# A change to a kernel

A Trainium2 kernel in raw Bass. Each change is traced through the code before it is run; then its result is given, and at the end why.

## The inputs

From the reference program:

~~~python
D_MODEL = 1024
BATCH = 1
SEQ = 1024
DEPTH = 2
CHUNK = 64
CONV_WIDTH = 512
CONV_GROUPS = 8
CONV_K = 3
RWKV_WIDTH = 512
RWKV_HEAD = 64
RWKV_HEADS = RWKV_WIDTH // RWKV_HEAD
D_DECAY_LORA = 64
D_AAA_LORA = 64
D_GATE_LORA = 128
A_COLS = 3 * CONV_WIDTH
RWKV_COLS = 3 * RWKV_WIDTH + D_DECAY_LORA + D_AAA_LORA + D_GATE_LORA
EVEN_IN_COLS = A_COLS + RWKV_COLS
EVEN_MIX_WIDTH = CONV_WIDTH + RWKV_WIDTH
N_HEADS = 16
N_KV_HEADS = 2
GROUP = N_HEADS // N_KV_HEADS
HEAD_DIM = 64
WINDOW = 128
WINDOW_CHUNKS = WINDOW // CHUNK
BAND = WINDOW_CHUNKS * CHUNK
QKV_COLS = (N_HEADS + 2 * N_KV_HEADS) * HEAD_DIM
D_FF = 4 * D_MODEL
EPS = 1e-6
LNX_EPS = 64e-5
NEG_INF = -1e30
N_EVEN = (DEPTH + 1) // 2
N_ODD = DEPTH // 2
kernel_name = "hybrid_conv_rwkv7_swa_sink_encoder"
_drawn_inputs = setup_inputs
def setup_inputs(seed: int = 0) -> dict:
    key = jax.random.key(seed)
    ks = jax.random.split(key, 32)
    nrm = lambda k, shape, scale: jax.random.normal(k, shape, jnp.float32) * scale
    d = D_MODEL
    return {
        "x": nrm(ks[0], (BATCH, SEQ, d), 1.0),
        "norm_mix": 1.0 + nrm(ks[1], (DEPTH, d), 0.02),
        "norm_mlp": 1.0 + nrm(ks[2], (DEPTH, d), 0.02),
        "mlp_up": nrm(ks[3], (DEPTH, d, D_FF), d ** -0.5),
        "mlp_down": nrm(ks[4], (DEPTH, D_FF, d), D_FF ** -0.5),
        "w_in_ab": nrm(ks[5], (N_EVEN, d, EVEN_IN_COLS), d ** -0.5),
        "conv_w": nrm(ks[6], (N_EVEN, CONV_K, CONV_WIDTH), CONV_K ** -0.5),
        "shift_mu": jax.random.uniform(ks[7], (N_EVEN, RWKV_COLS), jnp.float32),
        "w0": jax.random.uniform(ks[8], (N_EVEN, RWKV_WIDTH), jnp.float32, -3.0, 1.0),
        "w_decay2": nrm(ks[9], (N_EVEN, D_DECAY_LORA, RWKV_WIDTH), 0.5 * D_DECAY_LORA ** -0.5),
        "a0": nrm(ks[10], (N_EVEN, RWKV_WIDTH), 0.1),
        "w_aaa2": nrm(ks[11], (N_EVEN, D_AAA_LORA, RWKV_WIDTH), 0.5 * D_AAA_LORA ** -0.5),
        "w_gate2": nrm(ks[12], (N_EVEN, D_GATE_LORA, RWKV_WIDTH), D_GATE_LORA ** -0.5),
        "k_k": 0.85 + nrm(ks[13], (N_EVEN, RWKV_WIDTH), 0.05),
        "k_a": 1.0 + nrm(ks[14], (N_EVEN, RWKV_WIDTH), 0.05),
        "r_k": nrm(ks[15], (N_EVEN, RWKV_HEADS, RWKV_HEAD), 0.1),
        "lnx_w": 1.0 + nrm(ks[16], (N_EVEN, RWKV_WIDTH), 0.02),
        "lnx_b": nrm(ks[17], (N_EVEN, RWKV_WIDTH), 0.02),
        "w_out_ab": nrm(ks[18], (N_EVEN, EVEN_MIX_WIDTH, d), EVEN_MIX_WIDTH ** -0.5),
        "w_qkv": nrm(ks[19], (N_ODD, d, QKV_COLS), d ** -0.5),
        "q_gain": 1.0 + nrm(ks[20], (N_ODD, HEAD_DIM), 0.02),
        "k_gain": 1.0 + nrm(ks[21], (N_ODD, HEAD_DIM), 0.02),
        "sinks": nrm(ks[22], (N_ODD, N_HEADS), 0.5),
        "w_o": nrm(ks[23], (N_ODD, N_HEADS * HEAD_DIM, d), (N_HEADS * HEAD_DIM) ** -0.5),
    }
def setup_inputs(seed=0):
    import zlib
    import numpy as np
    out = dict(_drawn_inputs(seed))
    spreads = {}
    factors = {'w_decay2': 3.162,
     'a0': 3.376,
     'k_k': 8.0,
     'k_a': 3.184,
     'lnx_w': 8.0,
     'lnx_b': 8.0,
     'q_gain': 8.0,
     'k_gain': 8.0,
     'sinks': 4.662}
    for name, (base, spread) in spreads.items():
        noise = np.random.default_rng([zlib.crc32(name.encode()), seed]).standard_normal(out[name].shape)
        drawn = base * np.exp(spread * noise) if base else spread * noise
        out[name] = __import__('jax').numpy.asarray(drawn.astype(out[name].dtype))
    for name, factor in factors.items():
        out[name] = (out[name] * factor).astype(out[name].dtype)
    return out
~~~

## The kernel

This version passes the check below. Parts that the changes do not touch are left out, as marked.

~~~python
from contextlib import ExitStack
import numpy as np
import concourse.bass as bass
from concourse import mybir
from concourse.alu_op_type import AluOpType as ALU
ACT = mybir.ActivationFunctionType
AXX = mybir.AxisListType.X
F32 = mybir.dt.float32
F32R = mybir.dt.float32r
P = 128
D = 1024
S = 1024
KD = D // P
HALF = 512
NT = S // P
RH = 64
# ... lines 17 to 21 left out
NQ, NKV = 16, 2
WIN = 192
GF = 4
NG = 4096 // P // GF
C_ID, C_BLK, C_ONE, C_MU, C_MX, C_M0, C_RST, C_DIST = 0, 128, 256, 384, 640, 1408, 1536, 2048
C_END = C_DIST + 2 * WIN
V_MIX, V_MLP, V_MU, V_W0, V_A0, V_KK, V_KA, V_RK, V_LW, V_LB, V_CW, V_QG, V_KG = (
# ... lines 29 to 36 left out
def shape_constants():
# ... lines 38 to 51 left out
    key = np.arange(WIN)[None, :]
    dist = np.abs(row - key + RH).astype(np.float32)
    seen = (key // RH == row // RH) | (key // RH == row // RH + 1)
    c[:, C_DIST:C_DIST + WIN] = np.where(seen, dist, np.float32(1e34))
    first = seen & (key >= RH)
    c[:, C_DIST + WIN:C_END] = np.where(first, dist, np.float32(1e34))
    return c
def hybrid_trunk(nc, x, norm_mix, norm_mlp, mlp_up, mlp_down, w_in_ab, conv_w, shift_mu, w0,
# ... lines 60 to 63 left out
    def at(name, shape, kb, dt=F32):
        return nc.alloc_sbuf_tensor_at(name, [P] + shape, dt, offset=base + int(kb * 1024))
    X = at("residual", [KD, S], 0)
# ... lines 67 to 73 left out
    RKV = at("rkv", [12, S], 120)
    WA = at("decay_aaa_in", [S], 168)
    GL = at("gate_in", [S], 172)
    ST0 = at("stage0", [S + 4], 176)
    ST1 = at("stage1", [S + 4], 180.25)
    ST2 = at("stage2", [S + 4], 184.5)
    CON = at("constants", [C_END], 189)
# ... lines 81 to 86 stand in the diff
    XT8 = at("x_tile", [2, 8, P], 32)
    VROW = at("vector_rows", [P], 48)
    AR = at("a_r_dec", [2, 4, 2, P], 32)
    BK = at("b_k_dec", [2, 2, 4, P], 40)
    VC = at("v_chunk", [2, 4, P], 48)
    BON = at("bonus", [2, 4, P], 52)
    G1M = at("decay_in_mask", [2, 4, P], 56)
# ... lines 94 to 100 left out
    YL = at("y_level", [8, P], 176)
    XL = at("x_level", [8, P], 180)
    SS = at("state", [4, P], 184)
    SP_ = at("state_in", [4, P], 186)
    NV = at("nv_part", [4 * P], 104)
    UU = at("u_part", [4 * P], 106)
    T0, T1, T2, T3, T4 = (at(f"prep_t{n}", [4, P], 108 + 2 * n) for n in range(5))
# ... lines 108 to 119 stand in the diff
    PTA = at("probs_t_a", [NQ, P], 74)
    PTB = at("probs_t_b", [NQ, P], 82)
    STA = at("softmax_stats", [2, 6, NQ], 90)
    with ExitStack() as ctx:
        PS = ctx.enter_context(nc.psum_tensor("ps", [P, 8, HALF], F32))
        def sem(name):
            return ctx.enter_context(nc.semaphore(name))
        w_load = [sem("w_load0"), sem("w_load1")]
        w_hi, w_lo = sem("w_hi_done"), sem("w_lo_done")
        acc_done = sem("acc_done")
        acc_free = [sem("acc_free0"), sem("acc_free1")]
        h_tmp, h_hi, h_lo = sem("h_tmp"), sem("h_hi_done"), sem("h_lo_done")
        const_in, x_in = sem("const_in"), [sem("x_in0"), sem("x_in1")]
        vec_t, vec_ok, eps_set = sem("vectors_transposed"), sem("vectors_ready"), sem("eps_set")
        pads_zero, conv_zero, shift_zero = sem("attn_pads_zero"), sem("conv_zero"), sem("shift_zero")
        x_tr, x_ev = sem("x_transposed"), sem("x_evacuated")
        block = ctx.enter_context(nc.Block())
        seq = {"act": sem("act_waited"), "pool": sem("pool_waited"), "dve": sem("dve_waited")}
        def waited(engine, name):
            engine.sem_inc(seq[name], 1)
        ident = CON[:, C_ID:C_ID + P]
        blk = CON[:, C_BLK:C_BLK + P]
        ones = CON[:, C_ONE:C_ONE + P]
        def vb(row, n=4, m=P):
            return VT[:, row:row + n].unsqueeze(2).to_broadcast([P, n, m])
        def over(ap, n):
            return ap.unsqueeze(1).to_broadcast([P, n, ap.shape[1]])
        def acc(a_slot, half=None):
            return (PS[:, 2 * a_slot:2 * a_slot + 2, :] if half is None
                    else PS[:, 2 * a_slot + half, :])
# ... lines 150 to 160 left out
        def split_hi(act, slot, n, need):
            act.wait_ge(w_load[slot], 16 * n + 16)
            act.wait_ge(acc_done, need)
            nc.scalar.copy(WH[:, slot], WR[:, slot]).then_inc(w_hi, 1)
        def split_lo(dve, slot, u):
            dve.wait_ge(w_hi, u + 1)
            nc.vector.tensor_tensor(WL[:, slot], WR[:, slot], WH[:, slot].bitcast(F32),
                                    ALU.subtract).then_inc(w_lo, 1)
        def load_stage(sp, name, src, units):
            u0, _ = STAGE[name]
            with sp.Fori(0, units // 2) as i:
                for j in range(2):
                    load_unit(sp, j, u0 + 2 * i + j, src[:, :, bass.ds((2 * i + j) * P, P)])
        def load_mlp(sp, l):
            u0, _ = STAGE[f"mlp{l}"]
            with sp.Fori(0, NG) as g:
                for j in range(4):
                    load_unit(sp, j % 2, u0 + 8 * g + j, wup[l][:, :, bass.ds(g * 512 + j * P, P)])
                for d in range(4):
                    src = wdn[l][bass.ds(g, 1)].rearrange("a p k n -> p (a k) n")
                    load_unit(sp, d % 2, u0 + 8 * g + 4 + d, src[:, :, 256 * d:256 * d + 256], k=4)
        def product(t, slot, a_slot, a_half, u, nk, step, off, xh, xl, ready=None, order=None,
# ... lines 183 to 187 left out
            for n, k in enumerate(order):
                if ready is not None:
# ... lines 190 to 192 left out
                for ww, xx in ((w_h, xh), (w_h, xl), (w_l, xh)):
                    first, last = n == 0 and ww is w_h and xx is xh, n == nk - 1 and ww is w_l
                    for half in range(2):
                        m = nc.tensor.matmul(acc(a_slot, half), ww,
                                             xx[:, k, half * HALF:(half + 1) * HALF],
                                             start=first, stop=last)
            m.then_inc(acc_done, 1)
        def dense_pe(t, name, units, order=None, loops=None):
            u0, a0_ = STAGE[name]
            fill = H_FILL[name]
            with t.Fori(0, units // 2) as i:
# ... lines 204 to 206 left out
        act_lo = sem("mlp_lo_done")
        def mlp_pe(t, l):
            u0, a0_ = STAGE[f"mlp{l}"]
            with t.Fori(0, NG) as g:
# ... lines 211 to 218 left out
        sq_done, ss_add, ss_done = sem("squared"), sem("squares_added"), sem("sum_over_features")
        rms_done, rinv_done = sem("rms_done"), sem("rms_inverted")
        NORMS = {"in": 0, "mlp0": 1, "qkv": 2, "mlp1": 3}
        def residual_done(engine, name):
            if name == "in":
                engine.wait_ge(x_ev, 2 + NT)
            else:
                engine.wait_ge(acc_free[1], (STAGE[name][1] if name in STAGE else A_END) // 2 + 1)
        def norm_act(act, name):
# ... lines 228 to 236 left out
            nc.scalar.activation(ST2[:, 0:S], PS[:, 4:6, :].rearrange("p b n -> p (b n)"), ACT.Sqrt,
                                 bias=VT[:, 90:91], scale=1.0 / D).then_inc(rms_done, 1)
            for k in range(KD):
                act.wait_ge(h_tmp, 8 * n + k + 1)
                nc.scalar.copy(Hh[:, k], (ST0, ST1)[k % 2][:, 0:S]).then_inc(h_hi, 1)
        def norm_dve(dve, name, row):
            n, f = NORMS[name], H_FILL[name]
            for k in range(1, KD):
# ... lines 245 to 247 left out
                nc.vector.tensor_tensor(ST2[:, 0:S], ST2[:, 0:S], (ST0, ST1)[k % 2][:, 0:S],
                                        ALU.add).then_inc(ss_add, 1)
            dve.wait_ge(rms_done, n + 1)
            nc.vector.reciprocal(ST2[:, 0:S], ST2[:, 0:S]).then_inc(rinv_done, 1)
            dve.wait_ge(rinv_done, n + 1)
            for k in range(KD):
# ... lines 254 to 256 left out
                nc.vector.scalar_tensor_tensor(tmp[:, 0:S], X[:, k], VT[:, row + k:row + k + 1],
                                               ST2[:, 0:S], ALU.mult, ALU.mult).then_inc(h_tmp, 1)
# ... lines 259 to 261 left out
        def h_lo_split(dve, f, k, src, pos=None):
            pos = k if pos is None else pos
            dve.wait_ge(h_hi, 8 * f + pos + 1)
            nc.vector.tensor_tensor(Hl[:, k], src, Hh[:, k].bitcast(F32), ALU.subtract).then_inc(h_lo, 1)
        def norm_pe(t, name):
            n = NORMS[name]
            t.wait_ge(ss_add, 7 * n + 7)
            for half in range(2):
# ... lines 270 to 272 left out
        relu_sq, act_hi = sem("relu_squared"), sem("mlp_hi_done")
        def mlp_act(act, l, g, last=False):
# ... lines 275 to 277 left out
            for j in range(8):
                if not (last and j == 7):
                    split_hi(act, (j + 1) % 2, u0 // 2 + 4 * g + (j + 1) // 2, need[j + 1])
                if j < 4:
# ... lines 282 to 285 left out
                    nc.scalar.copy(ACh[:, j], ST1[:, 0:S]).then_inc(act_hi, 1)
        def mlp_dve(dve, l, g, last=False):
            u0, a0_ = STAGE[f"mlp{l}"]
            ag, n = a0_ + 12 * g, 4 * NG * l + 4 * g
            for j in range(8):
                if not (last and j == 7):
                    split_lo(dve, (j + 1) % 2, u0 + 8 * g + j + 1)
                if j < 4:
                    dve.wait_ge(acc_free[j % 2], a0_ // 2 + 6 * g + j // 2 + 2)
                    nc.vector.tensor_tensor(ST1[:, 0:S], ST0[:, 0:S], ST0[:, 0:S], ALU.mult).then_inc(relu_sq, 1)
                    dve.wait_ge(act_hi, n + j + 1)
                    nc.vector.tensor_tensor(ACl[:, j], ST1[:, 0:S], ACh[:, j].bitcast(F32),
                                            ALU.subtract).then_inc(act_lo, 1)
# ... lines 299 to 308 left out
        def residual_dve(dve, name, units):
            u0, a0_ = STAGE[name]
            with dve.Fori(0, units // 2) as i:
                for j in range(2):
# ... lines 313 to 315 left out
                    nc.vector.tensor_tensor(xk, xk, acc2(j).unsqueeze(1), ALU.add).then_inc(acc_free[j], 1)
        conv_step, conv_done, ya_out = sem("conv_step"), sem("conv_done"), sem("ya_out")
        gl_free = sem("conv_output_left")
        shift_diff, shift_done = sem("shift_diff"), sem("shift_done")
        lora_act = sem("lora_inputs_activated")
# ... lines 321 to 341 left out
        def shift_copy(act, n, slot, a):
# ... lines 343 to 345 left out
            nc.scalar.copy((ST0, ST1)[slot][:, 1:S + 1], acc2(slot)).then_inc(acc_free[slot], 1)
        def in_dve(dve):
# ... lines 348 to 350 left out
            with dve.Fori(0, 2) as i:
                for q in range(2):
# ... lines 353 to 359 left out
                    nc.vector.tensor_tensor(cu[:, 2:S + 2], ST1[:, 0:S], WA[:, :], ALU.mult).then_inc(conv_step, 1)
                    dve.wait_ge(conv_step, 4 * g + 1)
                    dve.wait_ge(gl_free, g + 1)
                    nc.vector.tensor_scalar(GL[:, :], cu[:, 2:S + 2], w[2], None, ALU.mult).then_inc(conv_step, 1)
                    for n in (1, 0):
                        dve.wait_ge(conv_step, 4 * g + 3 - n)
                        nc.vector.scalar_tensor_tensor(GL[:, :], cu[:, n:S + n], w[n], GL[:, :], ALU.mult,
                                                       ALU.add).then_inc(conv_step, 1)
                    dve.wait_ge(conv_step, 4 * g + 4)
                    nc.vector.tensor_tensor(GL[:, :], GL[:, :], ST0[:, 0:S], ALU.mult).then_inc(conv_done, 1)
# ... lines 370 to 381 left out
        def shift(dve, n, slot, half, dst):
            st = (ST0, ST1)[slot]
            dve.wait_ge(acc_free[slot], half + 2)
# ... lines 385 to 390 left out
        class Track:
            def __init__(self, name, steps):
                self.sem, self.steps, self.next = sem(name), steps, 0
            def done(self, instruction, step):
                assert self.steps[self.next] == step, (self.steps[self.next], step)
                self.next = (self.next + 1) % len(self.steps)
                instruction.then_inc(self.sem, 1)
            def wait(self, engine, chunk, step):
                engine.wait_ge(self.sem, len(self.steps) * chunk + (self.steps.index(step) + 1))
        two = (0, 1)
# ... lines 401 to 421 left out
        state_zero = sem("state_zero")
        def bank(n):
            return PS[:, n, :].rearrange("p (a m) -> p a m", m=P)
# ... lines 425 to 428 left out
        def prep_pool_step(pool, e, s, level):
            if level == 0:
                if not (isinstance(e, int) and e == 0):
                    prep_pe.wait(pool, e - 1, "za")
                    waited(pool, "pool")
# ... lines 434 to 460 left out
        def prep_act_step(act, e, s, level):
# ... lines 462 to 469 left out
            if level == 2:
# ... lines 471 to 473 left out
                prep_act.wait(act, e, "e1")
# ... lines 475 to 479 left out
        def prep_dve_step(dve, e, s, level):
# ... lines 481 to 500 left out
            if level == 3:
# ... lines 502 to 505 left out
                V.wait(dve, e, "rcp")
# ... lines 507 to 542 left out
        def out_act_step(act, o, level):
            if level == 0:
                out_dve.wait(act, o, "d")
                waited(act, "act")
                out_act.done(nc.scalar.activation(part(o, 8), part(o, 4), ACT.Square), "sq")
            if level == 1:
                out_pe.wait(act, o, "var")
                waited(act, "act")
                out_act.done(nc.scalar.activation(part(o, 8), bank(6), ACT.Sqrt, bias=VT[:, 91:92],
                                                  scale=1.0 / RH), "sd")
        def out_dve_step(dve, o, s, level):
# ... lines 554 to 558 left out
            if level == 2:
                out_act.wait(dve, o, "sd")
                waited(dve, "dve")
# ... lines 562 to 569 left out
        def chunk_pe(t, c, s, prep, outp):
# ... lines 571 to 578 left out
            for b in two:
                for q in two:
                    if b == 0 and q == 0:
                        if not (isinstance(c, int) and c == 0):
                            solve_dve.wait(t, c - 1, "s1")
                        first = 4
                    elif b == 0:
                        solve_act.wait(t, c, "tok1")
                        first = 0
                    elif q == 0:
                        solve_act.wait(t, c, "tok3")
                        first = 2
                    else:
                        solve_dve.wait(t, c, "m0")
                        first = 4
                    for j in range(4):
                        h = 4 * b + j
                        lo = RH * (h % 2)
# ... lines 597 to 640 left out
            for h in range(8):
                lo = RH * (h % 2)
# ... lines 643 to 660 left out
            for h in range(8):
                lo = RH * (h % 2)
# ... lines 663 to 669 left out
            for h in range(8):
                lo = RH * (h % 2)
# ... lines 672 to 674 left out
        def chunk_act(act, c, s, prep, outp):
# ... lines 676 to 697 left out
            waited(act, "act")
            T.done(nc.scalar.copy(part(c, 4), bank(6)), "o")
        def chunk_dve(dve, c, s, prep, outp):
            T, TT = solve_dve, nc.vector.tensor_tensor
            mask = CON[:, C_MU:C_MU + 2 * P].rearrange("p (a m) -> p a m", m=P)
            if not (isinstance(c, int) and c == 0):
                solve_pe.wait(dve, c - 1, "o")
            for b in two:
                for q, dst in ((0, MTRB), (1, NTRK)):
                    solve_pe.wait(dve, c, f"p{q + 1}_{b}")
                    first = {(0, 0): 4, (0, 1): 0, (1, 0): 2, (1, 1): 4}[b, q]
                    for par in two:
                        m = TT(dst[:, 4 * b + par:4 * b + 4:2].rearrange("p h a m -> p h (a m)"),
                               PS[:, first + par].rearrange("p (h m) -> p h m", h=2),
                               over(CON[:, C_MU:C_MU + 2 * P], 2), ALU.mult)
                    T.done(m, f"{'mn'[q]}{b}")
            prep_pool.wait(dve, c, "g1m")
            if isinstance(c, int) and c == 0:
# ... lines 716 to 718 left out
            T.done(TT(SP_[:, :], SS[:, :], G1M[:, s], ALU.mult), "s_in")
            for k in range(LEVELS):
                for b in two:
                    if k < LEVELS - 1:
                        solve_pe.wait(dve, c, f"dt{k}_{b}")
                        T.done(TT(heads(TI, b), heads(TI, b), bank(3 * b + 1), ALU.add), f"t{k}_{b}")
                    solve_pe.wait(dve, c, f"dtt{k}_{b}")
                    T.done(TT(heads(TIT, b), heads(TIT, b), bank(3 * b + 2), ALU.add), f"tt{k}_{b}")
# ... lines 727 to 732 left out
            T.done(TT(UU[:, :], PS[:, 3], ZZ[:, :], ALU.add), "u")
            solve_pe.wait(dve, c, "s")
            T.done(TT(SS[:, :], bank(4), SP_[:, :], ALU.add), "s1")
            T.wait(dve, c, "s1")
            T.done(TT(SS[:, :], SS[:, :], GS[:, s, 1].unsqueeze(2).to_broadcast([P, 4, P]), ALU.mult), "s")
        def chunk_pool(pool, c, s, prep, outp):
            T, TT = solve_pool, nc.gpsimd.tensor_tensor
            if not (isinstance(c, int) and c == 0):
                solve_pe.wait(pool, c - 1, "o")
            for b in two:
                solve_dve.wait(pool, c, f"m{b}")
                mt = MTRB[:, 4 * b:4 * b + 4, 0]
                T.done(TT(heads(TIT, b), mt, over(CON[:, C_M0:C_M0 + P], 4), ALU.mult), f"i{b}")
                T.wait(pool, c, f"i{b}")
                T.done(TT(heads(TIT, b), heads(TIT, b), over(ident, 4), ALU.add), f"tt_{b}")
                T.done(TT(heads(XL, b), mt, over(CON[:, C_MX:C_MX + P], 4), ALU.mult), f"x0_{b}")
            for k in range(LEVELS):
                if k > 0:
                    for b in two:
                        solve_pe.wait(pool, c, f"y{k - 1}_{b}")
                        T.done(TT(heads(XL, b), MTRB[:, 4 * b:4 * b + 4, 0],
                                  over(CON[:, C_MX + k * P:C_MX + (k + 1) * P], 4), ALU.mult), f"x{k}_{b}")
                if prep:
                    prep_pool_step(pool, c + 1, 1 - s, k)
        def recurrence(engine, chunk, prep_step, out_step):
            for level in range(LEVELS):
                prep_step(engine, 0, 0, level)
            chunk(engine, 0, 0, True, False)
            with engine.Fori(0, (NT - 2) // 2) as i:
                for j in two:
                    chunk(engine, 2 * i + (1 + j), 1 - j, True, True)
            chunk(engine, NT - 1, 1, False, True)
            for level in range(LEVELS):
                out_step(engine, NT - 1, level)
        OUT_ORDER = [4, 5, 6, 7, 0, 1, 2, 3]
        ya_back = sem("ya_back")
        def mixed_split(eng, act):
            for n, k in enumerate(OUT_ORDER):
# ... lines 771 to 773 left out
                if act:
                    if n == 0:
                        out_dve.wait(eng, NT - 1, "yb")
                    nc.scalar.copy(Hh[:, k], src).then_inc(h_hi, 1)
                else:
                    h_lo_split(eng, 1, k, src, pos=n)
        qk_copy, qk_sq, qk_ms, qk_sd, qk_rc, qk_norm = (sem("qk_copied"), sem("qk_squared"), sem("qk_mean_square"),
                                                        sem("qk_sqrt"), sem("qk_reciprocal"), sem("qk_normed"))
        k2_in, v_tr, v_tok = sem("k2_in"), sem("v_transposed"), sem("v_token_major")
        SQB = (SQ[:, 0:S], ST2[:, 0:S])
        STB = (ST0[:, 0:S], ST1[:, 0:S])
        def qkv_pe(t):
            u0, a0_ = STAGE["qkv"]
            def unit(j, slot, half, ready=None):
                product(t, slot, slot, a0_ // 2 + half, u0 + j, 8, P, 0, Hh, Hl, ready=ready)
            def mean_square(j, slot):
                t.wait_ge(qk_sq, j + 1)
                if not (isinstance(j, int) and j == 0):
                    t.wait_ge(qk_sd, j)
                for half in range(2):
                    m = nc.tensor.matmul(PS[:, 4 + half], blk, SQB[slot][:, half * HALF:(half + 1) * HALF],
# ... lines 795 to 799 left out
            with t.Fori(0, 4) as i:
# ... lines 801 to 804 left out
        def qkv_act(act):
            u0, a0_ = STAGE["qkv"]
            def step(j, slot, i):
                split_hi(act, 1 - slot, u0 // 2 + i + slot, a0_ + j + 2)
                act.wait_ge(acc_done, a0_ + j + 3)
                act.wait_ge(qk_norm, j + 1)
                nc.scalar.copy(STB[slot], acc2(slot)).then_inc(acc_free[slot], 1)
                act.wait_ge(acc_free[slot], a0_ // 2 + i + 2)
                nc.scalar.activation(SQB[slot], STB[slot], ACT.Square).then_inc(qk_sq, 1)
            def root(j, slot):
                act.wait_ge(qk_ms, j + 1)
                nc.scalar.activation(SQB[slot], PS[:, 4:6].rearrange("p b n -> p (b n)"), ACT.Sqrt,
                                     bias=VT[:, 90:91], scale=1.0 / RH).then_inc(qk_sd, 1)
# ... lines 818 to 820 left out
            with act.Fori(0, 3) as i:
# ... lines 822 to 829 left out
            nc.scalar.copy(VP[:, RH:RH + S], acc2(1)).then_inc(acc_free[1], 1)
            root(8, 0)
        def qkv_dve(dve):
# ... lines 833 to 835 left out
            def norm(j, slot, dst, gain):
                dve.wait_ge(qk_sd, j + 1)
                nc.vector.reciprocal(SQB[slot], SQB[slot]).then_inc(qk_rc, 1)
                dve.wait_ge(qk_rc, j + 1)
                nc.vector.scalar_tensor_tensor(dst, STB[slot], VT[:, gain:gain + 1], SQB[slot], ALU.mult,
                                               ALU.mult).then_inc(qk_norm, 1)
            def q(n):
                return Q[:, bass.ds(n, 1), :].rearrange("p a n -> p (a n)")
            step(0, 0)
            step(1, 1)
            norm(0, 0, Q[:, 0], V_QS)
            with dve.Fori(0, 3) as i:
                step(2 * i + 2, 0)
                norm(2 * i + 1, 1, q(2 * i + 1), V_QS)
                step(2 * i + 3, 1)
                norm(2 * i + 2, 0, q(2 * i + 2), V_QS)
# ... lines 852 to 973 stand in the diff
                    if k == 0:
                        pv_act.wait(eng, NT - 1, "o1")
                    nc.scalar.copy(Hh[:, k], Q[:, k]).then_inc(h_hi, 1)
                else:
                    h_lo_split(eng, 4, k, Q[:, k])
        out_tr, out_ev, out_st, out_dma = (sem("out_transposed"), sem("out_evacuated"), sem("out_staged"),
                                           [sem("out_dma0"), sem("out_dma1")])
        OT = at("out_tile", [2, KD, P], 64)
        @block.sync
        def _(sp):
            sp.dma_start(CON[:, :], consts).then_inc(const_in, 16)
            rows = [(V_MIX, norm_mix.rearrange("l (k p) -> (l k) p", p=P)),
# ... lines 986 to 995 left out
            for row, src in rows:
                sp.dma_start(VROW[row:row + src.shape[0], :], src).then_inc(const_in, 16)
            for half in two:
                sp.dma_start(VROW[V_QG:V_QG + 1, RH * half:RH * half + RH], q_gain).then_inc(const_in, 16)
                sp.dma_start(VROW[V_KG:V_KG + 1, RH * half:RH * half + RH], k_gain).then_inc(const_in, 16)
# ... lines 1001 to 1003 left out
            sp.dma_start(SNK[:, :], sinks.to_broadcast([P, NQ])).then_inc(const_in, 16)
            with sp.Fori(0, 2) as i:
                for q in range(2):
                    for r in range(3):
                        load_unit(sp, (3 * q + r) % 2, 6 * i + 3 * q + r,
                                  win[:, :, bass.ds(i * 256 + (512 * r + P * q), P)])
            with sp.Fori(0, 7) as i:
                for j in two:
                    load_unit(sp, j, 12 + 2 * i + j, win[:, :, bass.ds(i * 256 + (1536 + P * j), P)])
# ... lines 1013 to 1018 left out
            for j in two:
                sp.sem_inc(out_dma[j], 16)
            with sp.Fori(0, NT // 2) as i:
                for j in two:
                    sp.wait_ge(out_ev, 2 * i + j + 3)
                    sp.dma_start(oo[bass.ds(2 * i + j, 1)].rearrange("a p k n -> p (a k) n"), OT[:, j])\
                        .then_inc(out_dma[j], 16)
            for j in two:
                sp.wait_ge(out_dma[j], 16 * (NT // 2 + 1))
        @block.gpsimd
        def _(pool):
            pool.sem_inc(gl_free, 1)
            nc.gpsimd.memset(VT[:, 90:91], EPS).then_inc(eps_set, 1)
            nc.gpsimd.memset(VT[:, 91:92], LNX_EPS).then_inc(eps_set, 1)
            xin = x[0].rearrange("(t p) (k n) -> t p k n", p=P, n=P)
            with pool.Fori(0, NT // 2) as i:
                for j in two:
                    pool.wait_ge(x_tr, 2 * i + j + 1)
                    waited(pool, "pool")
                    pool.dma_start(XT8[:, j], xin[bass.ds(2 * i + j, 1)].rearrange("a p k n -> p (a k) n"))\
                        .then_inc(x_in[j], 16)
            for g in range(4):
                pool.wait_ge(conv_done, g + 2)
                pool.dma_start(ya_dram[g], GL[:, :]).then_inc(ya_out, 16)
                pool.wait_ge(ya_out, 16 * g + 16)
                pool.sem_inc(gl_free, 1)
            pool.wait_ge(lora_act, 2)
            nc.gpsimd.memset(SS[:, :], 0.0).then_inc(state_zero, 1)
            recurrence(pool, chunk_pool, prep_pool_step, lambda *a: None)
# ... lines 1048 to 1064 stand in the diff
            norm_act(act, "in")
            in_act(act)
            recurrence(act, chunk_act, prep_act_step, lambda e, o, l: out_act_step(e, o, l))
            mixed_split(act, True)
            split_hi(act, 0, 13, 28)
            residual_act(act, "out", 8)
            norm_act(act, "mlp0")
            with act.Fori(0, NG) as g:
# ... lines 1073 to 1079 stand in the diff
            with act.Fori(0, NG - 1) as g:
                mlp_act(act, 1, g)
            mlp_act(act, 1, NG - 1, last=True)
            residual_done(act, "end")
            with act.Fori(0, NT // 2) as i:
                for j in two:
                    act.wait_ge(out_tr, 2 * i + j + 1)
                    waited(act, "act")
                    nc.scalar.copy(XT8[:, j], X[:, :, bass.ds(i * 256 + j * P, P)]).then_inc(out_st, 1)
        @block.tensor
        def _(t):
# ... lines 1091 to 1094 left out
            nc.tensor.transpose(PS[:, 7, 0:V_ROWS], VROW[0:V_ROWS, :], ident[0:V_ROWS, 0:V_ROWS]).then_inc(vec_t, 1)
            with t.Fori(0, NT // 2) as i:
                for j in two:
                    t.wait_ge(x_in[j], 16 * i + 16)
                    t.wait_ge(x_ev, 2 * i + j + 1)
                    for k in range(KD):
                        m = nc.tensor.transpose(bank(2 * j + k // 4)[:, k % 4], XT8[:, j, k], ident)
                    m.then_inc(x_tr, 1)
            norm_pe(t, "in")
            with t.Fori(0, 13) as i:
                for j in two:
# ... lines 1106 to 1110 left out
            mlp_pe(t, 0)
            norm_pe(t, "qkv")
            qkv_pe(t)
            t.wait_ge(acc_free[1], STAGE["wo"][1] // 2 + 1)
            t.wait_ge(pads_zero, 3)
            for n in range(9):
                if n == 8:
# ... lines 1118 to 1124 stand in the diff
            with t.Fori(0, NT // 2) as i:
                for j in two:
                    t.wait_ge(out_st, 2 * i + j + 1)
                    t.wait_ge(out_ev, 2 * i + j + 1)
                    for k in range(KD):
                        m = nc.tensor.transpose(bank(2 * j + k // 4)[:, k % 4], XT8[:, j, k], ident)
                    m.then_inc(out_tr, 1)
        @block.vector
        def _(dve):
            dve.sem_inc(w_lo, 2)
            for j in two:
# ... lines 1136 to 1141 left out
            dve.sem_inc(qk_norm, 2)
            dve.wait_ge(vec_t, 1)
            nc.vector.tensor_copy(VT[:, 0:V_ROWS], PS[:, 7, 0:V_ROWS]).then_inc(vec_ok, 1)
            dve.wait_ge(vec_ok, 1)
            nc.vector.tensor_scalar(VT[:, V_QS:V_QS + 1], VT[:, V_QG:V_QG + 1], float(RH) ** -0.5, None,
                                    ALU.mult).then_inc(vec_ok, 1)
            dve.wait_ge(vec_ok, 2)
            with dve.Fori(0, NT // 2) as i:
                for j in two:
                    dve.wait_ge(x_tr, 2 * i + j + 3)
                    waited(dve, "dve")
                    for q in two:
                        m = nc.vector.tensor_copy(X[:, 4 * q:4 * q + 4, bass.ds(i * 256 + j * P, P)],
# ... lines 1155 to 1157 left out
            in_dve(dve)
            recurrence(dve, chunk_dve, prep_dve_step, lambda e, o, l: out_dve_step(e, o, 1, l))
            mixed_split(dve, False)
            split_lo(dve, 0, 26)
            residual_dve(dve, "out", 8)
            norm_dve(dve, "mlp0", V_MLP)
            with dve.Fori(0, NG) as g:
# ... lines 1165 to 1175 stand in the diff
            with dve.Fori(0, NG - 1) as g:
                mlp_dve(dve, 1, g)
            mlp_dve(dve, 1, NG - 1, last=True)
            with dve.Fori(0, NT // 2) as i:
                for j in two:
                    dve.wait_ge(out_tr, 2 * i + j + 3)
                    dve.wait_ge(out_dma[j], 16 * i + 16)
                    for q in two:
# ... lines 1184 to 1201 left out
~~~

## The check

Each version is built for the chip and then run in the instruction-level simulator with its race detector on. The run must end, and the outputs must be finite and agree with the reference within bounds. A version can fail by a data race, a semaphore race, a deadlock, NaN or inf, wrong values, a read of memory that it has not written, or a refusal by the build. The simulator fills memory that was never written with NaN and refuses most reads of bytes that still belong to an earlier tile.

## Change 1, to the kernel above

~~~diff
--- before.py
+++ after.py
@@ -81,6 +81,7 @@
     LOR = at("lora_w", [2, 4 * P], 198.5)
     VT = at("vectors", [96], 202.5)
     SNK = at("sink_cols", [NQ], 203)
+    NSNK = at("minus_sinks", [NQ], 203.0625)
     T6 = at("prep_t6", [4, P], 203.25)
     GS = at("decay_ends", [2, 2, 4], 205.5)
     GSR = at("decay_ends_raw", [2, 4], 205.75)
@@ -108,12 +109,10 @@
     T5 = at("prep_t5", [4, P], 118)
     WAG = at("lora_chunk", [P], 188)
     Q = at("q_then_o", [KD, S], 120)
-    K2 = at("k_both_halves", [NKV, S + RH], 152)
-    VP = at("v_padded", [S + 2 * RH], 161)
-    KN = at("k_normed", [S], 166)
-    SQ = at("squares", [S], 170)
+    K2 = at("k_zero_padded", [NKV, 2, S + RH], 152)
+    VP = at("v_padded", [S + 2 * RH], 169.5)
+    SQ = at("squares", [S], 190.5)
     QST = at("q_tile", [2, KD, P], 32)
-    KST = at("k_window", [2, NKV, WIN], 40)
     VST = at("v_window", [2, 2, P], 43)
     VTOK = at("v_token_major", [9, P], 45)
     PP = at("probs", [2, NQ, WIN], 50)
@@ -852,122 +851,175 @@
             step(8, 0)
             norm(7, 1, Q[:, 7], V_QS)
             step(9, 1)
-            norm(8, 0, KN[:, :], V_KG)
-        at_pool = Track("attn_pool", ["q", "k", "v"])
+            dve.wait_ge(qk_sd, 9)
+            nc.vector.reciprocal(SQB[0], SQB[0]).then_inc(qk_rc, 1)
+            dve.wait_ge(qk_rc, 9)
+            dve.wait_ge(pads_zero, 3)
+            for kv in two:
+                rows = slice(RH * kv, RH * kv + RH)
+                m = nc.vector.scalar_tensor_tensor(K2[rows, kv, kv, RH:RH + S], STB[0][rows], VT[rows, V_KG:V_KG + 1],
+                                                   SQB[0][rows], ALU.mult, ALU.mult)
+            m.then_inc(qk_norm, 1)
+        q_pool = Track("q_tile_pool", ["q"])
+        v_pool = Track("v_tile_pool", ["v"])
+        p_pool = Track("probs_pool", ["p1", "p3"])
         sc_pe = Track("score_pe", [f"sc{g}" for g in range(4)])
-        pv_pe = Track("pv_pe", [f"t{w}{g}" for g in range(4) for w in "ab"] + ["pv"])
-        sc_dve = Track("score_dve", [f"b{g}" for g in range(4)] + ["max", "m", "neg", "sink"])
-        pv_dve = Track("pv_dve", ["den", "rcp"] + [f"{w}{g}" for g in range(4) for w in "pe"])
-        sc_act = Track("score_act", ["sink"] + [f"e{g}" for g in range(4)])
-        pv_act = Track("pv_act", [f"e{g}" for g in range(4)] + ["o0", "o1"])
+        pv_pe = Track("value_pe", [f"t{w}{g}" for g in range(4) for w in "ab"] + ["pv"])
+        sc_dve = Track("score_dve", [f"{w}{g}" for g in range(4) for w in ("b", "max", "neg")] + ["sink"])
+        pv_dve = Track("value_dve", ["den", "rcp", "p0", "e0", "e1", "p2", "e2", "e3"])
+        sc_act = Track("score_act", [f"e{g}" for g in range(4)] + ["sink"])
+        pv_act = Track("value_act", [f"e{g}" for g in range(4)] + ["o0", "o1"])
+        ptb_zero, nsnk_ok = sem("probs_rest_zero"), sem("minus_sinks_ready")
         slopes = [2.0 ** (-8.0 * (h + 1) / NQ) for h in range(NQ)]
-        def scores_pool(pool, t, s):
-            if not (isinstance(t, int) and t < 2):
-                pv_pe.wait(pool, t - 2, "pv")
+        def at_start(tile, n):
+            return isinstance(tile, int) and tile < n
+        def score_banks(g):
+            return PS[:, 2 * (g % 2):2 * (g % 2) + 2, 0:2 * WIN]
+        def q_tile(pool, tile, s):
+            if not at_start(tile, 2):
+                sc_pe.wait(pool, tile - 2, "sc3")
                 waited(pool, "pool")
-            at_pool.done(nc.gpsimd.tensor_copy(QST[:, s], Q[:, :, bass.ds(t * P, P)]), "q")
-            at_pool.done(nc.gpsimd.tensor_copy(KST[:, s], K2[:, :, bass.ds(t * P, WIN)]), "k")
-            at_pool.done(nc.gpsimd.tensor_copy(VST[:, s], VTOK[:, bass.ds(t, 2), :]), "v")
-        def scores_pe(t, tile, s):
-            at_pool.wait(t, tile, "k")
-            for g in range(4):
-                if g >= 2:
-                    sc_dve.wait(t, tile, f"b{g - 2}")
-                elif not (isinstance(tile, int) and tile == 0):
-                    sc_dve.wait(t, tile - 1, f"b{g + 2}")
-                for j in range(4):
-                    h = 4 * g + j
-                    lo = RH * (h % 2)
-                    m = nc.tensor.matmul(PS[:, 2 * (g % 2) + j % 2, 256 * (j // 2):256 * (j // 2) + WIN],
-                                         QST[lo:lo + RH, s, h // 2], KST[lo:lo + RH, s, h // 8],
-                                         start=True, stop=True)
-                sc_pe.done(m, f"sc{g}")
-        def scores_dve(dve, t, s):
-            dist = C_DIST + WIN if isinstance(t, int) and t == 0 else C_DIST
-            if not (isinstance(t, int) and t < 2):
-                pv_pe.wait(dve, t - 2, "pv")
-            for g in range(4):
-                sc_pe.wait(dve, t, f"sc{g}")
-                for j in range(4):
-                    h = 4 * g + j
-                    m = nc.vector.scalar_tensor_tensor(
-                        PP[:, s, h], CON[:, dist:dist + WIN], -slopes[h],
-                        PS[:, 2 * (g % 2) + j % 2, 256 * (j // 2):256 * (j // 2) + WIN], ALU.mult, ALU.add)
-                sc_dve.done(m, f"b{g}")
-            sc_dve.wait(dve, t, "b3")
-            sc_dve.done(nc.vector.tensor_reduce(STA[:, s, 0], PP[:, s], AXX, ALU.max), "max")
-            sc_dve.wait(dve, t, "max")
-            sc_dve.done(nc.vector.tensor_tensor(STA[:, s, 1], STA[:, s, 0], SNK[:, :], ALU.max), "m")
-            sc_dve.wait(dve, t, "m")
-            sc_dve.done(nc.vector.tensor_scalar(STA[:, s, 2], STA[:, s, 1], -1.0, None, ALU.mult), "neg")
-            sc_dve.done(nc.vector.tensor_tensor(STA[:, s, 3], SNK[:, :], STA[:, s, 1], ALU.subtract), "sink")
-        def scores_act(act, t, s):
-            sc_dve.wait(act, t, "sink")
-            sc_act.done(nc.scalar.activation(STA[:, s, 5], STA[:, s, 3], ACT.Exp), "sink")
-            for h in range(NQ):
-                m = nc.scalar.activation(PP[:, s, h], PP[:, s, h], ACT.Exp, bias=STA[:, s, 2, h:h + 1],
-                                         accum_out=STA[:, s, 4, h:h + 1])
-                if h % 4 == 3:
-                    sc_act.done(m, f"e{h // 4}")
-        def values_dve(dve, t, s):
-            sc_act.wait(dve, t, "e3")
-            pv_dve.done(nc.vector.tensor_tensor(STA[:, s, 4], STA[:, s, 4], STA[:, s, 5], ALU.add), "den")
-            pv_dve.wait(dve, t, "den")
-            pv_dve.done(nc.vector.reciprocal(STA[:, s, 4], STA[:, s, 4]), "rcp")
-            pv_dve.wait(dve, t, "rcp")
-            def probs(g):
-                pg = PP[:, s, 4 * g:4 * g + 4]
-                pv_dve.done(nc.vector.tensor_tensor(
-                    pg, pg, STA[:, s, 4, 4 * g:4 * g + 4].unsqueeze(2).to_broadcast([P, 4, WIN]), ALU.mult), f"p{g}")
-            for g in range(4):
-                probs(g)
-                pv_pe.wait(dve, t, f"tb{g}")
-                pv_dve.done(nc.vector.tensor_copy(PTB[0:RH, 4 * g:4 * g + 4], bank(5)[0:RH]), f"e{g}")
-        def values_pe(t, tile, s):
-            for g in range(4):
+            q_pool.done(nc.gpsimd.tensor_copy(QST[:, s], Q[:, :, bass.ds(tile * P, P)]), "q")
+        def v_tile(pool, tile, s):
+            if not at_start(tile, 2):
+                pv_pe.wait(pool, tile - 2, "pv")
+                waited(pool, "pool")
+            v_pool.done(nc.gpsimd.tensor_copy(VST[:, s], VTOK[:, bass.ds(tile, 2), :]), "v")
+        def score_products(t, tile, s, g):
+            if g == 0:
+                q_pool.wait(t, tile, "q")
+            if g >= 2:
+                sc_dve.wait(t, tile, f"b{g - 2}")
+            elif not at_start(tile, 1):
+                sc_dve.wait(t, tile - 1, f"b{g + 2}")
+            for j in two:
+                m = nc.tensor.matmul(score_banks(g)[:, j].rearrange("p (a m) -> p a m", a=2), QST[:, s, 2 * g + j],
+                                     K2[:, g // 2, :, bass.ds(tile * P, WIN)], start=True, stop=True)
+            sc_pe.done(m, f"sc{g}")
+        def probs_transposes(t, tile, s, g):
+            if g % 2:
+                p_pool.wait(t, tile, f"p{g}")
+            else:
                 pv_dve.wait(t, tile, f"p{g}")
-                if g > 0:
-                    pv_act.wait(t, tile, f"e{g - 1}")
-                    pv_dve.wait(t, tile, f"e{g - 1}")
-                for j in range(4):
-                    m = nc.tensor.transpose(bank(4)[:, j], PP[:, s, 4 * g + j, 0:P], ident)
-                pv_pe.done(m, f"ta{g}")
-                for j in range(4):
-                    m = nc.tensor.transpose(bank(5)[0:RH, j], PP[:, s, 4 * g + j, P:WIN], ident)
-                pv_pe.done(m, f"tb{g}")
+            if g > 0:
+                pv_act.wait(t, tile, f"e{g - 1}")
+                pv_dve.wait(t, tile, f"e{g - 1}")
+            for j in range(4):
+                m = nc.tensor.transpose(bank(4)[:, j], PP[:, s, 4 * g + j, 0:P], ident)
+            pv_pe.done(m, f"ta{g}")
+            for j in range(4):
+                m = nc.tensor.transpose(bank(5)[0:RH, j], PP[:, s, 4 * g + j, P:WIN], ident)
+            pv_pe.done(m, f"tb{g}")
+        def value_products(t, tile, s):
             pv_act.wait(t, tile, "e3")
             pv_dve.wait(t, tile, "e3")
-            at_pool.wait(t, tile, "v")
-            if not (isinstance(tile, int) and tile == 0):
+            v_pool.wait(t, tile, "v")
+            if at_start(tile, 1):
+                t.wait_ge(ptb_zero, 1)
+            else:
                 pv_act.wait(t, tile - 1, "o1")
             for kv in range(NKV):
-                for par in two:
-                    o = PS[RH * par:RH * par + RH, 6 + kv].rearrange("p (a m) -> p a m", m=P)
-                    hs = slice(8 * kv + par, 8 * kv + 8, 2)
-                    nc.tensor.matmul(o, VST[:, s, 0, RH * kv:RH * kv + RH], PTA[:, hs], start=True, stop=False)
-                    m = nc.tensor.matmul(o, VST[0:RH, s, 1, RH * kv:RH * kv + RH], PTB[0:RH, hs],
-                                         start=False, stop=True)
+                for n, pt in enumerate((PTA, PTB)):
+                    for par in two:
+                        o = PS[RH * par:RH * par + RH, 6 + kv].rearrange("p (a m) -> p a m", m=P)
+                        m = nc.tensor.matmul(o, VST[:, s, n, RH * kv:RH * kv + RH], pt[:, 8 * kv + par:8 * kv + 8:2],
+                                             start=n == 0, stop=n == 1)
             pv_pe.done(m, "pv")
-        def values_act(act, t, s):
+        def round_pe(t, new, old, s):
             for g in range(4):
-                pv_pe.wait(act, t, f"ta{g}")
-                pv_act.done(nc.scalar.copy(PTA[:, 4 * g:4 * g + 4], bank(4)), f"e{g}")
-            pv_pe.wait(act, t, "pv")
-            waited(act, "act")
-            for kv in range(NKV):
-                pv_act.done(nc.scalar.copy(Q[:, 4 * kv:4 * kv + 4, bass.ds(t * P, P)], bank(6 + kv)), f"o{kv}")
-        def attention(engine, score, value):
-            score(engine, 0, 0)
-            score(engine, 1, 1)
-            if value:
-                value(engine, 0, 0)
-            with engine.Fori(0, (NT - 2) // 2) as i:
+                if new is not None and g < 3:
+                    score_products(t, new, s, g + 1)
+                if g == 3 and new is not None and not (isinstance(new, int) and new == NT - 1):
+                    score_products(t, new + 1, 1 - s, 0)
+                if old is not None:
+                    probs_transposes(t, old, 1 - s, g)
+            if old is not None:
+                value_products(t, old, 1 - s)
+        def round_dve(dve, new, old, s):
+            o = 1 - s
+            first = C_DIST + WIN if at_start(new, 1) else C_DIST
+            dist = CON[:, first:first + WIN]
+            for g in range(4):
+                hs = slice(4 * g, 4 * g + 4)
+                if new is not None:
+                    sc_pe.wait(dve, new, f"sc{g}")
+                    if not at_start(new, 2):
+                        pv_pe.wait(dve, new - 2, f"tb{g}")
+                    for j in range(4):
+                        h = 4 * g + j
+                        m = nc.vector.scalar_tensor_tensor(
+                            PP[:, s, h], dist, -slopes[h],
+                            score_banks(g)[:, j // 2, WIN * (j % 2):WIN * (j % 2) + WIN], ALU.mult, ALU.add)
+                    sc_dve.done(m, f"b{g}")
+                    sc_dve.wait(dve, new, f"b{g}")
+                    sc_dve.done(nc.vector.tensor_reduce(STA[:, s, 0, hs], PP[:, s, hs], AXX, ALU.max), f"max{g}")
+                    sc_dve.wait(dve, new, f"max{g}")
+                    sc_dve.done(nc.vector.scalar_tensor_tensor(STA[:, s, 2, hs], STA[:, s, 0, hs], -1.0, NSNK[:, hs],
+                                                               ALU.mult, ALU.min), f"neg{g}")
+                if old is not None:
+                    if g == 0:
+                        sc_act.wait(dve, old, "sink")
+                        pv_dve.done(nc.vector.tensor_tensor(STA[:, o, 4], STA[:, o, 4], STA[:, o, 5], ALU.add), "den")
+                        pv_dve.wait(dve, old, "den")
+                        pv_dve.done(nc.vector.reciprocal(STA[:, o, 4], STA[:, o, 4]), "rcp")
+                        pv_dve.wait(dve, old, "rcp")
+                    else:
+                        rest_copy(dve, old, g - 1)
+                    if g % 2 == 0:
+                        pv_dve.done(nc.vector.tensor_tensor(
+                            PP[:, o, hs], PP[:, o, hs], STA[:, o, 4, hs].unsqueeze(2).to_broadcast([P, 4, WIN]),
+                            ALU.mult), f"p{g}")
+            if new is not None:
+                sc_dve.wait(dve, new, "neg3")
+                sc_dve.done(nc.vector.tensor_tensor(STA[:, s, 3], SNK[:, :], STA[:, s, 2], ALU.add), "sink")
+            if old is not None:
+                rest_copy(dve, old, 3)
+        def rest_copy(dve, tile, g):
+            pv_pe.wait(dve, tile, f"tb{g}")
+            if g == 0 and not at_start(tile, 1):
+                pv_pe.wait(dve, tile - 1, "pv")
+            pv_dve.done(nc.vector.tensor_copy(PTB[0:RH, 4 * g:4 * g + 4], bank(5)[0:RH]), f"e{g}")
+        def round_act(act, new, old, s):
+            for g in range(4):
+                if new is not None:
+                    sc_dve.wait(act, new, f"neg{g}")
+                    for h in range(4 * g, 4 * g + 4):
+                        m = nc.scalar.activation(PP[:, s, h], PP[:, s, h], ACT.Exp, bias=STA[:, s, 2, h:h + 1],
+                                                 accum_out=STA[:, s, 4, h:h + 1])
+                    sc_act.done(m, f"e{g}")
+                    if g == 3:
+                        sc_dve.wait(act, new, "sink")
+                        sc_act.done(nc.scalar.activation(STA[:, s, 5], STA[:, s, 3], ACT.Exp), "sink")
+                if old is not None:
+                    pv_pe.wait(act, old, f"ta{g}")
+                    pv_act.done(nc.scalar.copy(PTA[:, 4 * g:4 * g + 4], bank(4)), f"e{g}")
+            if old is not None:
+                pv_pe.wait(act, old, "pv")
+                waited(act, "act")
+                for kv in range(NKV):
+                    pv_act.done(nc.scalar.copy(Q[:, 4 * kv:4 * kv + 4, bass.ds(old * P, P)], bank(6 + kv)), f"o{kv}")
+        def round_pool(pool, new, old, s):
+            o = 1 - s
+            if new is not None and not (isinstance(new, int) and new == NT - 1):
+                q_tile(pool, new + 1, o)
+            if old is not None:
+                pv_dve.wait(pool, old, "rcp")
+                for g in (1, 3):
+                    hs = slice(4 * g, 4 * g + 4)
+                    p_pool.done(nc.gpsimd.tensor_tensor(
+                        PP[:, o, hs], PP[:, o, hs], STA[:, o, 4, hs].unsqueeze(2).to_broadcast([P, 4, WIN]),
+                        ALU.mult), f"p{g}")
+            if new is not None:
+                v_tile(pool, new, s)
+        def attention(engine, one_round):
+            one_round(engine, 0, None, 0)
+            one_round(engine, 1, 0, 1)
+            with engine.Fori(0, (NT - 4) // 2) as i:
                 for j in two:
-                    score(engine, 2 * i + (2 + j), j)
-                    if value:
-                        value(engine, 2 * i + (1 + j), 1 - j)
-            if value:
-                value(engine, NT - 1, 1)
+                    one_round(engine, 2 * i + (2 + j), 2 * i + (1 + j), j)
+            one_round(engine, NT - 2, NT - 3, 0)
+            one_round(engine, NT - 1, NT - 2, 1)
+            one_round(engine, None, NT - 1, 0)
         def attn_split(eng, act):
             for k in range(KD):
                 if act:
@@ -1048,17 +1100,18 @@
             out_dve.wait(pool, NT - 1, "yb")
             pool.dma_start(RKV[:, 4:8], ya_dram.rearrange("g p n -> p g n")).then_inc(ya_back, 16)
             residual_done(pool, "qkv")
-            nc.gpsimd.memset(K2[:, :, 0:RH], 0.0).then_inc(pads_zero, 1)
+            nc.gpsimd.memset(K2[:, :, :, :], 0.0).then_inc(pads_zero, 1)
             nc.gpsimd.memset(VP[:, 0:RH], 0.0).then_inc(pads_zero, 1)
             nc.gpsimd.memset(VP[:, RH + S:], 0.0).then_inc(pads_zero, 1)
             pool.wait_ge(qk_norm, 2 + 9)
             for kv in two:
-                for half in two:
-                    pool.dma_start(K2[RH * half:RH * half + RH, kv, RH:RH + S],
-                                   KN[RH * kv:RH * kv + RH, :]).then_inc(k2_in, 16)
-            pool.wait_ge(k2_in, 64)
+                here, there = slice(RH * kv, RH * kv + RH), slice(RH * (1 - kv), RH * (1 - kv) + RH)
+                pool.dma_start(K2[there, kv, 1 - kv, RH:RH + S], K2[here, kv, kv, RH:RH + S]).then_inc(k2_in, 16)
             pool.wait_ge(v_tok, 3)
-            attention(pool, scores_pool, None)
+            q_tile(pool, 0, 0)
+            q_pool.wait(pool, 0, "q")
+            nc.gpsimd.memset(PTB[RH:P], 0.0).then_inc(ptb_zero, 1)
+            attention(pool, round_pool)
         @block.scalar
         def _(act):
             act.wait_ge(eps_set, 2)
@@ -1073,7 +1126,7 @@
                 mlp_act(act, 0, g)
             norm_act(act, "qkv")
             qkv_act(act)
-            attention(act, scores_act, values_act)
+            attention(act, round_act)
             attn_split(act, True)
             residual_act(act, "wo", 8)
             norm_act(act, "mlp1")
@@ -1118,7 +1171,9 @@
                     t.wait_ge(v_tok, 1)
                 m = nc.tensor.transpose(bank(6 + n // 4 % 2)[:, n % 4], VP[:, P * n:P * n + P], ident)
                 m.then_inc(v_tr, 1)
-            attention(t, scores_pe, values_pe)
+            t.wait_ge(k2_in, 32)
+            score_products(t, 0, 0, 0)
+            attention(t, round_pe)
             dense_pe(t, "wo", 8)
             norm_pe(t, "mlp1")
             mlp_pe(t, 1)
@@ -1165,11 +1220,13 @@
                 mlp_dve(dve, 0, g)
             norm_dve(dve, "qkv", V_MIX + KD)
             qkv_dve(dve)
+            nc.vector.tensor_scalar(NSNK[:, :], SNK[:, :], -1.0, None, ALU.mult).then_inc(nsnk_ok, 1)
+            dve.wait_ge(nsnk_ok, 1)
             for n in (0, 1, 2):
                 dve.wait_ge(v_tr, (4, 8, 9)[n])
                 rows = 4 if n < 2 else 1
                 nc.vector.tensor_copy(VTOK[:, 4 * n:4 * n + rows], bank(6 + n % 2)[:, 0:rows]).then_inc(v_tok, 1)
-            attention(dve, scores_dve, values_dve)
+            attention(dve, round_dve)
             attn_split(dve, False)
             residual_dve(dve, "wo", 8)
             norm_dve(dve, "mlp1", V_MLP + KD)
~~~

### Trace

1. Hunks.
- `NSNK` is new at 203.0625 KiB.
- `K2` becomes [2,2,1088] at 152, `VP` moves to 169.5, `SQ` to 190.5; `KN` and `KST` go.
- `qkv_dve` writes normed k into `K2` after `pads_zero`. Tracks are re-cut, `ptb_zero` and `nsnk_ok` are new. Attention becomes `round_*`, on banks 0-7.
- Pool zeroes all of `K2` and `PTB[RH:P]`, issues two DMAs instead of four, drops its `k2_in` wait.
- ACT calls `round_act`.
- PE waits `k2_in` 32 and issues the first score product.
- DVE fills `NSNK`.

2. Do the moved buffers overlap live data? `SNK` is 64 B and ends at 203.0625; `NSNK` ends at 203.125, below `T6`. `K2` is 17408 B, 152 to 169. `VP` is 4608 B, 169.5 to 174, below `ST0` at 176. The old K2/VP/KN/SQ spanned the same 152 to 174. `CON` spans 189 to 198.5, and `SQ` at 190.5 to 194.5 covers its columns 384 to 1407, that is `C_MU` and `C_MX`. Their printed readers are `chunk_dve` and `chunk_pool`, in the recurrence, which feeds `mixed_split` long before `qkv_act`. `ident`, `blk`, `ones` (below 384) and `C_DIST` (2048 on) stay intact.

3. Who writes `K2`? The memset follows `residual_done(pool, "qkv")`. DVE waits `pads_zero` 3, then writes `K2[rows, kv, kv, 64:1088]`; `STB`, `VT` and `SQB` operands share `rows`, so start quadrants agree. Pool waits `qk_norm` 11; the DMA fills `K2[there, kv, 1-kv]`. Two DMAs give 32, and PE waits for that full sum. `K2[:, kv, a]` then holds k in partition half a and zeros in the other, each byte written under that name.

4. Score mapping. Stationary `QST[:, s, 2g+j]` holds heads 4g+2j and 4g+2j+1 in its halves. Moving [128,2,192] gives 384 columns in bank 2(g%2)+j, block a belonging to head 4g+2j+a. DVE reads head 4g+j from bank `j // 2`, block `j % 2`: g=1, j=3 is bank 3, columns 192 to 383, head 7. `g // 2` gives kv 0 for heads 0-7. Tile 7 reads columns 896 to 1087 of 1088. The moving operand now carries `bass.ds(tile * P, WIN)` with a loop register; no printed PE line did so before, and the Trainium skill does not say whether a matmul accepts it. This point stays open.

5. Softmax. min(-max, -sink) equals -max(max, sink), and `SNK + STA[:, s, 2]` equals sink minus m, both as before. `nsnk_ok` orders the same-engine read of `NSNK`; `max{g}` waits `b{g}`, `neg{g}` waits `max{g}`, `sink` waits `neg3`.

6. Track order against the assert. Rounds are new = 0, 1, then 2 to 5 in two trips, 6, 7, None, with s = new % 2. `sc_pe`: sc0 of tile 0 is issued up front, each round emits sc1, sc2, sc3, then sc0 of the next, omitted at 7. `pv_dve` emits den, rcp, p0, e0, e1, p2, e2, e3, equal to its list. `sc_act` emits e0 to e3, then sink. The lists match.

7. Is there a cycle? Round new=3, old=2.
- DVE b0 needs sc0(3) and tb0(1), both from the round before. den needs ACT sink(2), also earlier. p0 follows.
- PE: sc1 needs b3(2); ta0/tb0 need p0; sc2 needs b0; ta1 needs pool p1, ACT e0, DVE e0.
- DVE e0 comes after b1, which needs only sc1. ACT e0 needs neg0 and ta0.
- Pool: `q_tile(4)` needs sc3(2), p1 and p3 need rcp(2), `v_tile(3)` needs pv(1).
- PE g=3: sc0(4) needs q(4) and b2(3); ta3 needs p3 and both e2.
- ACT sink needs DVE sink, which follows DVE e2, which needs tb2, which needs ACT e1, already issued.
- pv(2) needs both e3, v(2), o1(1).
Every wait points backward. Round 0 skips the old side; `q_tile(1)` has no wait. The final round has only the old side and ends with o1(7) for `attn_split`.

8. Reuse of `PP` and `STA`. b{g}(new) overwrites `PP[:, s, hs]` after `pv_pe.wait(dve, new - 2, f"tb{g}")`; those transposes waited p{g}(new-2). ACT's `accum_out` into `STA[:, s, 4, h]` waits neg{g}, hence lies behind p{g}(new-2), the last reader, on DVE or Pool. `STA[:, s, 2]` and `[.., 3]` were last read by ACT for new-2, covered by `sc_act.wait(dve, old, "sink")` a round earlier; that count, 5·old+5, includes e0 to e3. `STA[:, s, 5]` is rewritten after DVE sink(new), and DVE had waited for its own den(new-2). Pool's p1 and p3 wait rcp, touch disjoint heads, and use SBUF only.

9. Staging. `QST[:, s]` is rewritten after sc3(tile-2), its last reader; `VST[:, s]` after pv(tile-2). ACT writes `Q` columns of old after pv(old), which descends from q(old). `PTA` is rewritten after ACT waited pv(old-1); `PTB` e0 waits pv(tile-1).

10. `PTB` upper half. The memset follows `v_tok` 3, so it is behind the qkv matmuls; the Trainium skill, "TensorE: Matmul & The Clock Gate", states that matmuls finish in program order. DVE writes rows 0-63 only. PE waits `ptb_zero` at tile 0. The rows of `VST[:, s, 1]` that meet the zeros must be finite: `VTOK` tiles 1-7 hold v, and tile 8 rows 64-127 come from `VP[:, RH + S:]`, zeroed. The added terms are exact zeros.

11. Interleaved accumulation. In bank 6+kv the order is par 0 start, par 1 start, par 0 stop, par 1 stop. par 0 writes partitions 0-63, par 1 writes 64-127. The Trainium skill, "PSUM — Partial Sum Buffer", states that a start clears bits only on the quadrants written and that groups in different quadrants of a bank are independent; its warning concerns row tiles, and all four matmuls now contract 128 rows.

12. Bank guards. sc{g} waits b{g-2}, or b{g+2} of the previous tile, on the same bank pair. At tile 0, banks 2-3 are freed by the `acc_free[1]` wait; banks 0-1 and 4-5 by the chain copy, square, `root(8, 0)`, `qk_norm`, `k2_in`. ta0(tile) follows pv(tile-1), which waited both e3. Banks 6-7 at tile 0 are behind `v_pool`, hence `v_tok` 3, and later behind o1. `dense_pe(t, "wo")` has its waits in lines left out; `attn_split` waits o1(7), which descends from b3(7).

13. Removed waits. Pool no longer reads `K2` after its DMAs, so `k2_in` 64 moves to PE as 32. The `pv` wait of `scores_dve` is replaced by the per-group waits of step 8.

14. No fault follows from the printed lines. The riskiest new access is PE reading `K2` directly, closed for ordering by `t.wait_ge(k2_in, 32)`; next is `SQ` over `CON`, closed by the column range in step 2. The remaining risk is a build refusal of the register-offset moving operand. The forecast is a pass.

Verdict before the run: it passes the check (chance of passing: 62 in 100).

### Result

The version failed with a data race.

~~~text
RaceCondition: Serialization hazard (Pool instruction with Q7 core 0 writing SBUF partitions 64-79 then Pool instruction with Q7 core 4 writing SBUF partitions 64-79): the earlier instruction is Pool instruction #180 and engine Pool is only synchronized with Pool instructions through #179 when the current instruction issues; two Q7 cores both reading, or both writing, the same 16 SBUF partitions at the same time can corrupt data and hang the Pool engine (seen on trn2 hardware). Make the Pool engine wait for the earlier instruction's completion before it issues the current one.
Earlier instruction:
I-815 :  PL Memset wait:S[q_tile_pool]>=1 out=[dt.float32@probs_t_b_107_set+131072:[[2048, 64], [1, 2048]]] mode=Const constant=0  update:S[probs_rest_zero]++1
Current instruction:
I-816 :  PL TensorCopy out=[dt.float32@q_tile_102_set+1024:[[2048, 128], [1, 1024]]] in=[dt.float32@q_then_o_98_set+128:[[8192, 128], [1024, 8], [1, 128]]]  update:S[q_tile_pool]++1
~~~

## Trying a fix

The message pairs Pool #180, I-815, the memset of `PTB[RH:P]` (64 partitions), with I-816, the 128-partition copy into `QST[:, 1]`. Q7 cores are counted from the operand's start partition. The memset starts at 64, so its core 0 writes 64-79; the copy starts at 0, so its core 4 writes 64-79. Pool is synchronized only through #179. The added memset precedes `attention(pool, round_pool)`, whose first action is `q_tile(pool, 1, 1)`; `at_start` skips that call's wait. `q_pool.wait(pool, 0, "q")` guards only the memset's other side. The repair makes Pool wait for `ptb_zero` before the copy; placing the wait right after the memset covers every later Pool instruction. The other printed Pool compute operands in this phase start at partition 0, so none shares the slip.

~~~diff
--- before.py
+++ after.py
@@ -1112,4 +1112,5 @@
             q_pool.wait(pool, 0, "q")
             nc.gpsimd.memset(PTB[RH:P], 0.0).then_inc(ptb_zero, 1)
+            pool.wait_ge(ptb_zero, 1)
             attention(pool, round_pool)
         @block.scalar
~~~

The memset alone raises `ptb_zero`, once, so the wait for 1 is met by its completion and the copy into `QST[:, 1]` cannot begin earlier. PE waits for the same count and nothing lowers it, so no cycle or semaphore race arises. No memory is added. The remaining risk is a second fault hidden behind the first, in the bank handovers at the start of attention or in the interleaved groups of banks 6 and 7. Chance of passing: 80 in 100.

The patched version passed the check.

The run confirms that waiting for `ptb_zero` on Pool removes the reported hazard and that no further fault shows; the patched version was not run on a chip. The patch cures the fault, since the memset completes before any later Pool instruction issues. It gives up the overlap of the memset's tail with the copy of query tile 1; every part of the change stays.

## Why change 1 failed

The deciding rule comes from the message: two Q7 cores must not both write, or both read, the same 16 partitions at once, even at different bytes. `PTB` starts at 82 KiB, `QST[:, 1]` at 36 KiB. The Trainium skill, "GPSIMD Engine Reference", agrees that consecutive Pool instructions are no barrier between cores. Before the change, the attention copies on Pool all covered 128 partitions, with no such memset among them. The message reports the hazard as seen on trn2.

The trace in hindsight. Step 10 examined the memset only for what precedes it, for DVE's writes to the same tile and for its PE reader: "PE waits `ptb_zero` at tile 0." It never looked at the next instruction on Pool. Step 7 had the fact, "`q_tile(1)` has no wait", but weighed it only as a deadlock question. Neither step asked whether Pool instructions on disjoint bytes need an order.

The printed code showed the gap: `q_pool.wait(pool, 0, "q")` separates the memset from the full-width copy before it, although the two share no data, and nothing separates it from the full-width copy of the next tile after it. The memset is also the only printed Pool compute instruction that starts at a partition other than 0.

Step 14's "No fault follows from the printed lines" is therefore false, and so is its claim that "The remaining risk is a build refusal of the register-offset moving operand". The point left open in step 4 closed: the build accepted the register-offset moving operand, which the patched version keeps. Step 7's "which needs only sc1" is incomplete: b1 of tile 3 also waits for `tb1` of tile 1, but that comes from the round before, so no cycle follows.

To carry over. When a change adds a GpSimd compute instruction with an operand that starts at another partition than those of the Pool compute instructions around it, count the Q7 cores from each operand's start. Where two different cores would both write, or both read, the same 16 partitions, Pool must wait for the earlier instruction's completion before it issues the later one, even if the bytes differ. A Pool self-wait on one side only, or a wait skipped by a first-tile condition such as `at_start`, marks the place to look.
